# A change to a kernel

A Trainium2 kernel in raw Bass. Each change is traced through the code before it is run; then its result is given, and at the end why.

## The inputs

From the reference program:

~~~python
D_MODEL = 1024
BATCH = 1
SEQ = 512
DEPTH = 1
D_MIX = D_MODEL
DA_HEADS = 4
DA_HEAD_DIM = 64
DA_VAL_DIM = 2 * DA_HEAD_DIM
DA_QK = DA_HEADS * 2 * DA_HEAD_DIM
DA_WIDTH = DA_HEADS * DA_VAL_DIM
ML_HEADS = 4
ML_HEAD_DIM = (D_MIX - DA_WIDTH) // ML_HEADS
ML_WIDTH = ML_HEADS * ML_HEAD_DIM
ML_CONV = 4
ML_CHUNK = 64
IN_SPLITS = (DA_QK, DA_QK, DA_WIDTH, ML_WIDTH, ML_WIDTH, ML_WIDTH, ML_WIDTH, ML_HEADS, ML_HEADS)
N_IN = sum(IN_SPLITS)
MEM_LEN = 256
X_HEADS = 4
X_HEAD_DIM = D_MODEL // X_HEADS
N_GROUPS = 4
EXPERTS_PER_GROUP = 8
N_EXPERTS = N_GROUPS * EXPERTS_PER_GROUP
TOP_K = 2
D_EXPERT = 512
MOE_BLOCK = 128
Q_BLOCK = 128
ROPE_THETA = 10000.0
EPS = 1e-6
DEPTH_2 = 2
N_A = DEPTH_2 // 2
N_B = DEPTH_2 - N_A
CONV_CH = D_MODEL
CONV_W = 3
HEAD_DIM = 64
N_HEADS = D_MODEL // HEAD_DIM
N_KV_HEADS = 4
GROUP = N_HEADS // N_KV_HEADS
WINDOW = 128
BLOCK = 128
ROT_DIM = HEAD_DIM // 4
ROPE_THETA_2 = 500000.0
NEG_INF = -1e30
_drawn_inputs = setup_inputs
def setup_inputs(seed=0):
    out = dict(first_inputs(seed))
    for name, value in second_inputs(seed + 1).items():
        if name != "x":
            out[name + "_2"] = value
    return out
def setup_inputs(seed=0):
    import zlib
    import numpy as np
    out = dict(_drawn_inputs(seed))
    spreads = {}
    factors = {'ml_conv_b': 2.809,
     'ml_norm_g': 2.915,
     'norm_x_g': 4.585,
     'norm_mem_g': 5.724,
     'b_router_group': 3.744,
     'b_router_expert': 4.88,
     'ln_a_2': 2.677,
     'ln_kv_2': 8.0,
     'k_norm_2': 8.0,
     'ln_b_2': 8.0,
     'q_norm_2': 8.0,
     'sinks_2': 64.0}
    for name, (base, spread) in spreads.items():
        noise = np.random.default_rng([zlib.crc32(name.encode()), seed]).standard_normal(out[name].shape)
        drawn = base * np.exp(spread * noise) if base else spread * noise
        out[name] = jnp.asarray(drawn.astype(out[name].dtype))
    for name, factor in factors.items():
        out[name] = (out[name] * factor).astype(out[name].dtype)
    return out
~~~

## The kernel

This version passes the check below. Parts that the changes do not touch are left out, as marked.

~~~python
import math
from contextlib import ExitStack
import numpy as np
import concourse.bass as bass
from concourse import mybir
F32 = mybir.dt.float32
F32R = mybir.dt.float32r
BF16 = mybir.dt.bfloat16
I32 = mybir.dt.int32
U32 = mybir.dt.uint32
ALU = mybir.AluOpType
ACT = mybir.ActivationFunctionType
AX = mybir.AxisListType
P = 128
D = 1024
SEQ = 512
NT = SEQ // P
KD = D // P
MEM = 256
MT = MEM // P
HEADS = 4
DA_DIM = 64
# ... lines 23 to 27 left out
GROUPS = 4
EXPERTS = 32
PER_GROUP = EXPERTS // GROUPS
SLOTS = 64
TILES = SEQ // SLOTS
OVER = 2 * SEQ // SLOTS - 1
ITEMS = EXPERTS + OVER
NOWHERE = 4096.0
WH = 16
# ... lines 37 to 39 left out
CHUNK = 4096
HALF = CHUNK // 2
# ... lines 42 to 45 left out
CONST_AT = {}
# ... lines 47 to 51 left out
def shape_constants():
    c = np.zeros((P, CONST_N), np.float32)
    def put(name, a):
        at, n = CONST_AT[name]
# ... lines 56 to 87 left out
def first_plan():
    plan = [(("x_t", k), "dve") for k in range(KD)]
# ... lines 90 to 119 left out
    for i in range(16 + 2):
        if i < 16:
            plan.append((("xs", i), "act"))
        if i >= 2:
# ... lines 124 to 134 stand in the diff
    for half in range(2):
        for name, by in (("c", "act"), ("u", "dve"), ("z", "act"), ("b", "dve")):
            plan += [((name, j), by) for j in range(4 * half, 4 * half + 4)]
# ... lines 138 to 180 left out
        self.filled = filled
        self.after = after
        self.emptied = of_engine
def number(opened, closed, by, base, act0, dve0):
    assert sorted(map(str, opened)) == sorted(map(str, closed))
    count, emptied = {"act": act0, "dve": dve0}, {}
# ... lines 187 to 189 left out
    filled = {what: base + n + 1 for n, what in enumerate(closed)}
    uses = {}
    for n, what in enumerate(opened):
        last = opened[n - 8] if n >= 8 else None
        after = (by[last], emptied[last]) if last else None
# ... lines 195 to 202 left out
def build(nc, a, out):
# ... lines 204 to 206 left out
    U, act1, dve1 = number(order1, order1, dict(plan1), 0, 0, 0)
    V, _, _ = number(*second_plan(), n1, act1, dve1)
    ctx = ExitStack()
    with ctx:
# ... lines 211 to 213 left out
        def sem(name):
            if name not in sems:
                sems[name] = ctx.enter_context(nc.semaphore(name))
            return sems[name]
# ... lines 218 to 223 left out
        ring = [region(f"ring{i}", CHUNK) for i in range(5)]
        X = sb("X", NT * D)
        XN = region("XN", NT * D)
        HT = region("HT", KD * SEQ)
        A0 = region("A0", KD * SEQ)
        A1 = region("A1", KD * (SEQ + CONV1 - 1))
        B0 = sb("B0", NT * SEQ)
        B1 = sb("B1", NT * HEADS * (P + 1))
        B2 = sb("B2", NT * SEQ)
        E = region("E", NT * SEQ)
# ... lines 234 to 241 left out
        y_dram = nc.dram_tensor("y_dram", (4 * SEQ, 512), F32).ap()
        def const(name, rows=P):
            at, n = CONST_AT[name]
            return cst[0:rows, at:at + n]
        ident = const("ident")
        taken = [0]
        def col(n):
            at = taken[0]
# ... lines 250 to 252 left out
        g_mix, g_x, g_mem, g_ffn, g_a, g_kv, g_b = (col(KD) for _ in range(7))
# ... lines 254 to 258 left out
        router_b = col(GROUPS + EXPERTS)
        k_gain, q_gain, sink, sink_hr, sink_neg = col(WD), col(WD), col(WH), col(WH), col(WH)
        ss, ms, root, rstd = col(80), col(80), col(80), col(80)
# ... lines 262 to 266 left out
        def f3(t, shape, at=0):
            n = int(np.prod(shape))
            v = t[:, at:at + n]
            if len(shape) == 2:
                return v.rearrange("p (a b) -> p a b", a=shape[0])
            return v.rearrange("p (a b c) -> p a b c", a=shape[0], b=shape[1])
        x_rows, xn, hT = f3(X, (NT, D)), f3(XN, (NT, D)), f3(HT, (KD, SEQ))
# ... lines 274 to 283 left out
        yT = f3(XN, (KD, SEQ))
# ... lines 285 to 294 left out
        mem_rows = f3(A1, (MT, D))
        memT, mem_lo = f3(A0, (KD, MEM)), f3(A0, (KD, MEM), KD * MEM)
        lowT = f3(ring[4], (KD, SEQ))
# ... lines 298 to 305 stand in the diff
        xgT = [f3(B0, (4, 2, SLOTS), 512 * b) for b in range(2)]
        gT = [f3(B0, (4, SLOTS), 1024 + 256 * b) for b in range(2)]
        sil = [B1[:, 0:512], B1[:, 512:1024]]
        gg = [B1[:, 1024:1536], B1[:, 1536:2048]]
        tab_w = B2[:, 2 * ITEMS:3 * ITEMS]
        router_w = f3(B2, (KD, GROUPS + EXPERTS), 256)
        sel1h = f3(B2, (2, NT, EXPERTS), 600)
        selb = f3(B2, (NT, EXPERTS), 860)
        rw = B2[:, 1000:2048]
        tab_g, tab_s = ints[:, 0:ITEMS], ints[:, ITEMS:2 * ITEMS]
        idx_g = [ints[:, 2 * ITEMS + q:2 * ITEMS + q + 1] for q in range(4)]
# ... lines 317 to 319 left out
        dve_n, pool_n = [0], [0]
        act_step, dve_step, pool_step = sem("act_step"), sem("dve_step"), sem("pool_step")
        bank_filled = sem("bank_filled")
        emptied = {"act": sem("emptied_by_act"), "dve": sem("emptied_by_dve")}
        def wait_emptied(eng, use):
            eng.wait_ge(emptied[use.by], use.emptied)
        def then_own(eng, ins, step, n):
            n[0] += 1
            ins.then_inc(step, 1)
            eng.wait_ge(step, n[0])
        def w_cols(w, c0, n=512):
            return w.rearrange("(p k) n -> p k n", k=KD)[:, :, c0:c0 + n]
        def w_nat(w, c0, n=512):
            return w.rearrange("(k p) n -> p k n", p=P)[:, :, c0:c0 + n]
        lg = f3(rw, (NT, GROUPS + EXPERTS), 0)
        el = f3(rw, (NT, PER_GROUP), 224)
        dif, pexp = f3(rw, (NT, 8), 256), f3(rw, (NT, 8), 320)
        tmp_g, tmp_e = f3(rw, (NT, GROUPS), 288), f3(rw, (NT, PER_GROUP), 352)
        most_g, most_1, most_2, chosen_g = (rw[:, 160 + NT * n:160 + NT * (n + 1)] for n in range(4))
# ... lines 339 to 349 stand in the diff
        g_fin = B0[:, 0:D]
        cbuf, zbuf = f3(B2, (4, SEQ)), f3(B0, (4, SEQ))
        vbuf = f3(B1, (4, SEQ + CONV2 - 1))
# ... lines 353 to 367 left out
        def add_chunk(name, src, us, last, by_half=True):
            chunk_no[name] = len(chunk_list)
            chunk_list.append((src, us[last].filled, by_half))
# ... lines 371 to 377 left out
        for n in range(2):
            add_chunk(f"xk{n}", w_cols(a["w_xk"][0], 512 * n), U, ("xk", 4 * n + 3))
        for n in range(2):
            add_chunk(f"xv{n}", w_cols(a["w_xv"][0], 512 * n), U, ("xv", n, MT - 1))
# ... lines 382 to 388 stand in the diff
                add_chunk(f"{name}{n}", w_cols(w_a, D * f + 512 * n), V, (name, 4 * n + 3))
        for n in range(2):
            add_chunk(f"wa{n}", w_nat(a["w_out_a_2"][0], 512 * n), V, ("wa", n, 3), n == 0)
# ... lines 392 to 403 left out
        def quarter(g, high):
            at = HALF * (g % 2)
# ... lines 406 to 421 left out
        we_loaded = [[sem(f"we_loaded{b}{j}") for j in range(3)] for b in range(3)]
        def expert_weights(e):
            one = lambda w: w[0, bass.ds(e, 1)]
            return [one(a["w1"]).rearrange("o (h p k) n -> p (o h) (k n)", h=2, p=P),
                    one(a["w3"]).rearrange("o (h p k) n -> p (o h) (k n)", h=2, p=P),
                    one(a["w2"]).rearrange("o (p k) n -> p (o k n)", p=P)]
        def as_expert(t, j):
            return f3(t, (2, 2048)) if j < 2 else t[:, 0:CHUNK]
        def w_slot_as(b, j):
            return as_expert(w_slot[b][j], j)
        block = ctx.enter_context(nc.Block())
        @block.sync
        def _(sp):
# ... lines 435 to 442 left out
            for c in range(first_chunks):
# ... lines 444 to 447 left out
                if c == 0:
                    sp.dma_start(w_gates, w_cols(w_in, 3584, 8)).then_inc(sem("w_gates_loaded"), 16)
                if c == 1:
                    for dst, name, k in ((g_x, "norm_x_g", KD), (g_mem, "norm_mem_g", KD), (g_ffn, "norm_ffn_g", KD),
                                         (g_a, "ln_a_2", KD), (g_b, "ln_b_2", KD)):
                        sp.dma_start(dst, a[name][0].rearrange("(p k) -> p k", k=k)).then_inc(sem("more_loaded"), 16)
                    sp.dma_start(g_kv, a["ln_kv_2"].rearrange("(p k) -> p k", k=KD)).then_inc(sem("more_loaded"), 16)
# ... lines 455 to 458 left out
            for b in range(2):
                for j, src in enumerate(expert_weights(b)):
                    if b == 0 and j == 2:
                        sp.wait_ge(bank_filled, U["mem_t", KD // 2 - 1].filled)
                    elif b == 0:
                        wait_half_read(sp, 2 * chunk_no["xw0"] + 1)
                    else:
                        wait_half_read(sp, 2 * chunk_no["xw1"] + 1)
                    sp.dma_start(w_slot_as(b, j), src).then_inc(we_loaded[b][j], 16)
# ... lines 468 to 474 stand in the diff
            def load_expert(e, slot, before):
                for j, src in enumerate(expert_weights(e)):
# ... lines 477 to 484 stand in the diff
                    load_expert(2 * i + b, 1 - b, 2 * i + b - 1)
            for n, c in enumerate(("u0", "c0")):
                sp.wait_ge(h_done, EXPERTS - 1 + n)
                for h in range(2):
                    load_half(2 * chunk_no[c] + h)
            wait_emptied(sp, U["table",])
            n = sp.value_load(over_n, min_val=0, max_val=OVER)
            with sp.If(n > 0):
                with sp.Fori(0, OVER) as k:
                    sp.wait_ge(sem("y_ready"), k + EXPERTS)
                    e = sp.value_load(over_e[0:1, bass.ds(k, 1)], min_val=0, max_val=EXPERTS - 1)
                    for j, src in enumerate(expert_weights(e)):
                        sp.dma_start(as_expert(over_slot[j], j), src).then_inc(sem("ov_w_loaded"), 16)
            sp.wait_ge(sem("rows_stored"), 1)
            sp.wait_ge(sem("pe_left_experts"), 1)
# ... lines 500 to 517 left out
        def _(pool):
# ... lines 519 to 563 left out
            for t in range(NT):
                pool.dma_start(x_rows[:, t, :], a["x"][0, P * t:P * t + P, :]).then_inc(sem("x_again"), 16)
            low_parts(chunk_no["xk0"], first_chunks)
            pool.wait_ge(bank_filled, U["xs", 15].filled)
            rg = a["w_router_group"][0].rearrange("(p k) n -> p k n", k=KD)
            re = a["w_router_expert"][0].rearrange("(p k) n -> p k n", k=KD)
            pool.dma_start(router_w[:, :, 0:GROUPS], rg).then_inc(sem("router_loaded"), 16)
            pool.dma_start(router_w[:, :, GROUPS:], re).then_inc(sem("router_loaded"), 16)
            for t in range(NT):
# ... lines 573 to 602 stand in the diff
                    b = q % 2
                    if not last:
# ... lines 605 to 616 left out
            with pool.If(n > 0):
                with pool.Fori(1, OVER + 1) as k:
                    index(idx_g[0], tab_g[:, bass.ds(k + (EXPERTS - 1), 1)], sem("ov_gather_idx"), k)
# ... lines 620 to 636 left out
        def _(pe):
            done = [0]
            def fill(us, *what):
                u = us[what]
                assert u.opened == done[0], what
                done[0] += 1
                if u.after:
                    pe.wait_ge(emptied[u.after[0]], u.after[1])
                return bank[u.bank]
            def gemm(o, lhs, rhs, n=KD):
                for k in range(n):
                    last = pe.matmul(o, lhs(k), rhs(k), start=(k == 0), stop=(k == n - 1))
                return last.then_inc(bank_filled, 1)
# ... lines 650 to 654 left out
            def split_gemm(o, lhs, rhs):
                for k in range(KD):
                    last = passes(o, lhs, rhs, k, k == 0, k == KD - 1)
                return last.then_inc(bank_filled, 1)
# ... lines 659 to 663 left out
            def chunk(name):
                c = chunk_no[name]
                wait_split(pe, c, 1)
                return weights(c)
# ... lines 668 to 680 left out
            def to_rows(name, us, fills, hi, lo):
                gemm_by_half(name, us, fills, 512, lambda m, part, k: (hi[:, k, P * m:P * m + P], lo[:, k, P * m:P * m + P]),
                             lambda m, part, k: part(k))
# ... lines 684 to 688 left out
            def turn(us, name, src, ready):
                for k in range(KD):
                    o = fill(us, name, k)
                    for t in range(NT):
                        if k == 0:
                            pe.wait_ge(ready, t + 1)
                        last = pe.transpose(o[:, P * t:P * t + P], src[:, t, k:D:KD], ident)
                    last.then_inc(bank_filled, 1)
# ... lines 697 to 805 left out
            for i in range(16 + 2):
# ... lines 807 to 811 left out
                if i >= 2:
# ... lines 813 to 819 left out
                    if t == NT - 1:
                        wait_emptied(pe, U["xp", j])
                        for d in range(2):
                            c0 = MEM * h + P * d
# ... lines 824 to 846 stand in the diff
            pe.wait_ge(emptied["act"], act1)
            pe.wait_ge(emptied["dve"], dve1)
            h_done, y_done, xg_turned, g_turned = sem("h_done"), sem("y_done"), sem("xg_turned"), sem("g_turned")
# ... lines 850 to 865 left out
            def down(b, slot):
                w = as_expert(slot[2], 2).rearrange("p (k n) -> p k n", k=4)
                for k in range(4):
                    for hf in range(2):
                        last = pe.matmul(bank[6 + b][64 * hf:64 * hf + 64, :], gT[b][:, k, :],
                                         w[:, k, 512 * hf:512 * hf + 512], start=(k == 0), stop=(k == 3),
                                         skip_group_check=True)
# ... lines 873 to 880 left out
            def step_hidden(i, b):
                slot, held = slot_of(i, b)
# ... lines 883 to 886 left out
            def step_down(i, b, first=False):
                e = 2 * i + b
                slot, held = slot_of(i, b)
# ... lines 890 to 1008 left out
            for i in range(16 + 3):
# ... lines 1010 to 1024 left out
                if 2 <= i < 18:
# ... lines 1026 to 1028 left out
                    for kt in window_tiles(j):
                        o = fill(V, "wp", j, kt)
                        for q in range(4):
                            c0 = P * (kt - (nb == 0))
# ... lines 1033 to 1053 left out
        def _(act):
            done = emptied["act"]
            def filled(u):
                act.wait_ge(bank_filled, u.filled)
                return bank[u.bank]
            summed = [0]
            def sums(src, t, c, out_=None):
                n = summed[0]
                summed[0] += 1
                if out_ is None:
# ... lines 1064 to 1071 stand in the diff
                    for h in range(2):
                        high_half(name, h)
            def high_half(name, h):
# ... lines 1075 to 1079 left out
                if name in chunk_gain:
                    gain = chunk_gain[name]
                    for k in range(4):
                        last = act.activation(r32(hi[:, k, :]), raw[:, k, :], ACT.Copy,
                                              scale=gain[:, 4 * h + k:4 * h + k + 1])
# ... lines 1085 to 1092 left out
            act.wait_ge(sem("one_ready"), 1)
            act.activation(root[:, 79:80], ms[:, 79:80], ACT.Sqrt)
# ... lines 1095 to 1101 stand in the diff
                act.activation(r32(hT[:, k, :]), o[:, :], ACT.Copy, scale=g_mix[:, k:k + 1])\
# ... lines 1103 to 1105 left out
                act.activation(r32(hi), lo, ACT.Copy).then_inc(sem("dq_high_ready"), 1)
            high_parts("dk")
            for j in range(HEADS):
                o = filled(U["qk", j])
                act.activation(qkT[:, j, :], o[:, :], ACT.Copy).then_inc(done, 1)
# ... lines 1111 to 1125 left out
            for i in range(16 + 3):
                if i < 16 and i % 4 == 0:
                    high_parts(("mk", "mv", "mo", "wo0")[i // 4])
                if i < 16:
# ... lines 1130 to 1134 left out
                    for m in range(2):
                        c = 2 * (i % 2) + m
                        o = filled(U["ds", i, m])
                        act.activation(e_buf[:, i % 2, m, 0:n], o[:, 0:n], ACT.Exp, bias=neg[:, c:c + 1],
                                       scale=DA_DIM ** -0.5, accum_out=zsum[:, c:c + 1]).then_inc(done, 1)
                    if i < 8:
                        o = filled(U["proj", i])
                        act.activation(mqkT[:, i, :], o[:, :], ACT.Copy).then_inc(done, 1)
                    elif i >= 12:
                        o = filled(U["proj", i])
                        act.activation(moT[:, i - 12, :], o[:, :], ACT.Copy).then_inc(done, 1)
                if i >= 3:
# ... lines 1147 to 1149 left out
                    act.activation(o_rows[:, qb, h, :], o[:, 0:P], ACT.Copy).then_inc(act_step, 1)
                    act.wait_ge(act_step, 2 + j)
                    act.activation(o[:, 0:P], o[:, 0:P], ACT.Square, accum_out=ss[:, 32 + j:33 + j]).then_inc(done, 1)
                if i == 11:
                    act.wait_ge(sem("conv_done"), 8)
# ... lines 1155 to 1161 stand in the diff
                o = filled(U["m_row", h])
                act.wait_ge(sem("diag_ready"), h + 1)
# ... lines 1164 to 1172 left out
                    act.activation(d_buf[:, n % 2, 0:P], arg_diag[:, h % 2, P * kb:P * kb + P], ACT.Exp,
                                   bias=bias).then_inc(sem("d_ready"), 1)
# ... lines 1175 to 1181 stand in the diff
            for m in range(8):
                if m < 4:
                    o = filled(U["y_t", m])
                    act.activation(r32(yT[:, m, :]), o[:, :], ACT.Copy, scale=g_sub_s)\
                       .then_inc(sem("high_ready"), 1)
# ... lines 1187 to 1193 stand in the diff
                sums(x_rows, t, 8 + t)
            act.wait_ge(sem("more_loaded"), 16 * 8)
            for k in range(KD // 2):
                o = filled(U["mem_t", k])
                for kk in range(2):
# ... lines 1199 to 1205 stand in the diff
                    high_parts("xv0")
                o = filled(U["xk", m])
                act.activation(xkT[:, m, :], o[:, 0:MEM], ACT.Copy).then_inc(done, 1)
            high_cols(U, "x1_t", g_x)
            high_parts("xv1")
            for n in range(2):
                if n == 1:
                    high_parts("xq0")
                for t in range(MT):
                    o = filled(U["xv", n, t])
                    act.activation(xv_rows[:, t, 512 * n:512 * n + 512], o[:, :], ACT.Copy).then_inc(done, 1)
            high_parts("xq1")
            for m in range(8):
# ... lines 1219 to 1221 left out
                act.activation(xqT[:, m, :], o[:, :], ACT.Copy).then_inc(done, 1)
            high_parts("xw1")
            for i in range(16 + 2):
# ... lines 1225 to 1232 left out
                if i >= 2 and (i - 2) % NT == NT - 1:
                    for d in range(2):
# ... lines 1235 to 1247 stand in the diff
            def silu(b):
                return act.activation(sil[b][SLOTS:P, :], bank[2 + b][0:SLOTS, :], ACT.Silu)
            def gated_cols(b):
                return act.activation(gT[b], bank[4 + b][:, 0:4 * SLOTS].rearrange("p (k s) -> p k s", k=4), ACT.Copy)
            def pair(i, first=False):
                for b in range(2):
                    e = 2 * i + b
                    act.wait_ge(h_done, e + 1)
# ... lines 1256 to 1259 left out
                    if not first:
                        act.wait_ge(sem("y_done"), e - 1)
# ... lines 1262 to 1265 left out
            act.wait_ge(sem("y_done"), EXPERTS)
            wait_emptied(act, U["table",])
# ... lines 1268 to 1276 left out
            for t in range(NT + 1):
                if t < NT:
                    act.wait_ge(sem("x3_ready"), t + 1)
                    sums(x_rows, t, 16 + t)
# ... lines 1281 to 1287 stand in the diff
                   .then_inc(sem("x4_ready"), 1)
            high_cols(V, "x4_t", g_a)
            for n in range(2):
                js = range(4 * n, 4 * n + 4)
                for j in js:
# ... lines 1293 to 1295 left out
                    act.activation(cbuf[:, j % 4, :], o[:, :], ACT.Copy).then_inc(done, 1)
# ... lines 1297 to 1303 left out
                for j in js:
                    wait_emptied(act, V["b", j])
                    act.activation(r32(yT[:, j, :]), y2_lo[:, j, :], ACT.Copy).then_inc(sem("high_ready"), 1)
                high_parts(("u1", "wa1")[n])
            def high_tile(t):
                for b in range(2):
                    o = filled(V["x5_t", t, b])
                    act.activation(r32(hT[:, 4 * b:4 * b + 4, P * t:P * t + P]),
                                   o[:, :].rearrange("p (k q) -> p k q", k=4), ACT.Copy).then_inc(sem("high_ready"), 1)
# ... lines 1313 to 1319 stand in the diff
                        high_half("kv", t // 2)
            high_half("q0", 0)
            high_tile(NT - 1)
            high_half("q0", 1)
            for t in range(NT):
                o = filled(V["kv", t])
                act.activation(k_rows[:, WKV * t:WKV * t + WKV, :], o[:, 0:256].rearrange("p (g d) -> p g d", g=WKV),
# ... lines 1327 to 1333 stand in the diff
                    o = filled(V["q", n, t])
                    act.wait_ge(sem("sq_used"), NT * n + t + 1)
# ... lines 1336 to 1342 stand in the diff
                act.activation(zT[:, m, :], o[:, :], ACT.Silu).then_inc(done, 1)
            high_half("wb0", 0)
            for p in range(8):
                o = filled(V["q_t", p])
                act.activation(q2T[:, p, :], o[:, :], ACT.Copy).then_inc(done, 1)
# ... lines 1348 to 1351 left out
            def high_of(j):
# ... lines 1353 to 1355 left out
                act.activation(r32(v(yT2)), v(lowT), ACT.Copy).then_inc(sem("high_ready"), 1)
# ... lines 1357 to 1382 left out
        def _(dve):
            done = emptied["dve"]
            def filled(u):
                dve.wait_ge(bank_filled, u.filled)
                return bank[u.bank]
            def own(ins):
                then_own(dve, ins, dve_step, dve_n)
            ss_total, ms_total = [0], [0]
            def rstds(n_sums, spans):
                ss_total[0] += n_sums
                ms_total[0] += 1
                if n_sums:
                    dve.wait_ge(sem("ss_ready"), ss_total[0])
                for c0, c1, width in spans:
                    last = dve.tensor_scalar(ms[:, c0:c1], ss[:, c0:c1], 1.0 / width, EPS, ALU.mult, ALU.add)
                last.then_inc(sem("ms_ready"), 1)
                dve.wait_ge(sem("root_ready"), ms_total[0])
                own(dve.reciprocal(rstd[:, spans[0][0]:spans[-1][1]], root[:, spans[0][0]:spans[-1][1]]))
            def normalise(c0, ready):
                for t in range(NT):
                    dve.tensor_scalar(xn[:, t, :], x_rows[:, t, :], rstd[:, c0 + t:c0 + t + 1], None, ALU.mult)\
                       .then_inc(ready, 1)
# ... lines 1405 to 1587 left out
            def add_rows(us, name):
                for n in range(2):
                    for t in range(NT):
                        o = filled(us[name, n, t])
                        v = x_rows[:, t, 512 * n:512 * n + 512]
                        dve.tensor_tensor(v, o[:, :], v, ALU.add).then_inc(done, 1)
# ... lines 1594 to 1607 left out
            for i in range(16 + 2):
# ... lines 1609 to 1614 left out
                if 1 <= i <= 16:
                    j = i - 1
                    c = j % 8
                    wait_emptied(dve, U["xs", j])
# ... lines 1619 to 1621 left out
                if i >= 2:
# ... lines 1623 to 1629 left out
                    if t == NT - 1:
                        for d in range(2):
                            o = filled(U["xo", h, d])
                            wait_high()
# ... lines 1634 to 1648 stand in the diff
            def columns(n):
                return const("item_row")[:, 0:n].unsqueeze(1).to_broadcast([P, NT, n])
            def first_max(vals, n, most, index, tmp):
# ... lines 1652 to 1656 left out
            first, second = ea[:, 0:NT], ea[:, NT:2 * NT]
# ... lines 1658 to 1668 left out
            own(dve.tensor_tensor(sel8, const("item_row")[:, 0:EXPERTS].unsqueeze(1).to_broadcast([P, 2 * NT, EXPERTS]),
                                  ea.unsqueeze(2).to_broadcast([P, 2 * NT, EXPERTS]), ALU.is_equal))
            dve.tensor_tensor(selb, sel1h[:, 0], sel1h[:, 1], ALU.add).then_inc(sem("chosen_ready"), 1)
            dve.tensor_tensor(dif[:, :, 0:GROUPS], groups, over(most_g, GROUPS), ALU.subtract)
            dve.tensor_tensor(dif[:, :, GROUPS], most_2, most_1, ALU.subtract).then_inc(sem("dif_ready"), 1)
# ... lines 1674 to 1678 left out
            for c in range(2):
                last = dve.tensor_scalar(toks[:, NT * c:NT * c + NT], const("tok_col"), SEQ * c - NOWHERE, None, ALU.add)
            own(last)
            for c in range(2):
# ... lines 1683 to 1709 stand in the diff
            own(dve.tensor_tensor(item, item, ovb, ALU.mult))
            own(dve.tensor_tensor(item, item, ea, ALU.add))
            own(dve.scalar_tensor_tensor(slot, jt, -float(SLOTS), rk, ALU.mult, ALU.add))
            def each(v, n):
                return v.unsqueeze(2).to_broadcast([P, 2 * NT, n])
            dve.tensor_tensor(oh_slot, const("slot_row").unsqueeze(1).to_broadcast([P, 2 * NT, P]), each(slot, P),
# ... lines 1716 to 1724 stand in the diff
                                  ovend[0:1, :].unsqueeze(1).to_broadcast([1, OVER + 1, EXPERTS]), ALU.is_ge))
            own(dve.tensor_reduce(over_row, over_cmp.rearrange("p (k e) -> p k e", e=EXPERTS), AX.X, ALU.add))
# ... lines 1727 to 1730 left out
            dve.tensor_copy(tab_w, o[:, 2 * ITEMS:3 * ITEMS]).then_inc(done, 1)
            wait_emptied(dve, U["table",])
# ... lines 1733 to 1743 left out
                    dve.wait_ge(sem("h_done"), e - 1)
# ... lines 1745 to 1753 left out
                dve.wait_ge(sem("y_done"), e + 1)
# ... lines 1755 to 1802 left out
               .then_inc(sem("ms_ready"), 1)
# ... lines 1804 to 1989 left out
~~~

## The check

Each version is built for the chip and then run in the instruction-level simulator with its race detector on. The run must end, and the outputs must be finite and agree with the reference within bounds. A version can fail by a data race, a semaphore race, a deadlock, NaN or inf, wrong values, a read of memory that it has not written, or a refusal by the build. The simulator fills memory that was never written with NaN and refuses most reads of bytes that still belong to an earlier tile.

## Change 1, to the kernel above

~~~diff
--- before.py
+++ after.py
@@ -124,11 +124,15 @@
             plan.append((("xp", i - 2), "dve"))
             if (i - 2) % NT == NT - 1:
                 plan += [(("xo", (i - 2) // NT, d), "dve") for d in range(2)]
-    plan += [(("xw", n, t), "dve") for n in range(2) for t in range(NT)]
-    plan += [(("x2_t", k), "act" if k % 2 == 0 else "dve") for k in range(KD)]
-    plan += [(("route", t), "dve") for t in range(NT)]
-    plan += [(("rank", t), "dve") for t in range(NT)] + [(("count",), "dve")]
-    plan += [(("table",), "dve")]
+    plan += [(("xw", 0, t), "dve") for t in range(NT)]
+    for t in range(NT + 2):
+        if t < NT:
+            plan.append((("xw", 1, t), "dve"))
+        if t >= 2:
+            plan.append((("route", t - 2), "dve"))
+        if 1 <= t <= NT:
+            plan += [(("x2_t", t - 1, 0), "act"), (("x2_t", t - 1, 1), "dve")]
+    plan += [(("rank",), "dve"), (("table",), "dve")]
     return plan
 def second_plan():
     plan = [(("x4_t", k), "dve") for k in range(KD)]
@@ -298,8 +302,9 @@
         y2_lo = f3(A0, (KD, SEQ))
         xqT, xkT, xv_rows = f3(A0, (KD, SEQ)), f3(B2, (KD, MEM)), f3(B0, (MT, D))
         xe = f3(E, (4, MEM))
+        xn2, spare2 = f3(A0, (NT, D)), f3(B1, (2, D))
         pT = f3(B1, (2, MT, SEQ))
-        w_slot = [[ring[1], ring[3], A1], [ring[0], ring[2], ring[4]], [A0, HT, XN]]
+        w_slot = [[ring[1], ring[3], A1], [ring[0], ring[2], ring[4]], [XN, HT, A0]]
         over_slot = w_slot[2]
         xg = [E[:, 0:512], E[:, 512:1024], B0[:, 1536:2048], B2[:, 1024:1536]]
         y_sb = [E[:, 1024:1536], E[:, 1536:2048]]
@@ -339,11 +344,14 @@
         sel8 = f3(B2, (2 * NT, EXPERTS), 600)
         of_group = f3(E, (NT, GROUPS, PER_GROUP), 1280)
         of_choice, of_choice8 = f3(E, (2, NT, EXPERTS), 1280), f3(E, (2 * NT, EXPERTS), 1280)
-        rk, ovb, ea, slot, item, comb, tokg, toks = (rw[:, 384 + 8 * n:392 + 8 * n] for n in range(8))
+        rk, ovb, ea, slot, item, tokg, toks, comb = (rw[:, 384 + 8 * n:392 + 8 * n] for n in range(8))
+        values = f3(rw, (3, 2 * NT), 424)
         r4b, zg, half5 = (rw[:, 448 + 4 * n:452 + 4 * n] for n in range(3))
         oh_slot, oh_item = f3(B1, (2 * NT, P)), f3(B0, (2 * NT, 3, ITEMS))
         is_item = f3(rw, (2 * NT, ITEMS), 480)
         cnt, nov, ovend, ovbase, zero32 = (E[:, 1024 + EXPERTS * n:1024 + EXPERTS * (n + 1)] for n in range(5))
+        cnt_steps = f3(E, (EXPERTS, TILES - 1), 1536)
+        rk_steps = f3(E, (2 * NT, TILES - 1), 1760)
         over_cmp = E[0:1, 1280:1280 + (OVER + 1) * EXPERTS]
         over_row = E[0:1, 1900:1900 + OVER + 1]
         y_back = [f3(XN if t < 2 else A0, (2, D), 2048 * (t % 2)) for t in range(NT)]
@@ -382,7 +390,7 @@
         for n in range(2):
             add_chunk(f"xq{n}", w_cols(a["w_xq"][0], 512 * n), U, ("xq", 4 * n + 3))
         for n in range(2):
-            add_chunk(f"xw{n}", w_nat(a["w_xo"][0], 512 * n), U, ("xw", n, 3))
+            add_chunk(f"xw{n}", w_nat(a["w_xo"][0], 512 * n), U, ("xw", n, 3), n == 0)
         first_chunks = len(chunk_list)
         for n in range(2):
             for f, name in ((1, "c"), (2, "u"), (3, "z"), (0, "b")):
@@ -468,7 +476,7 @@
             h_done, y_done = sem("h_done"), sem("y_done")
             for j, src in enumerate(expert_weights(2)):
                 if j < 2:
-                    sp.wait_ge(bank_filled, U[(("xs", 15), ("route", NT - 1))[j]].filled)
+                    sp.wait_ge(bank_filled, U[(("xw", 1, NT - 1), ("route", NT - 1))[j]].filled)
                 else:
                     sp.wait_ge(sem("xn_stored"), 16 * 2 * NT)
                 sp.dma_start(w_slot_as(2, j), src).then_inc(we_loaded[2][j], 16)
@@ -477,8 +485,14 @@
                     sp.wait_ge(h_done if j < 2 else y_done, before)
                     sp.wait_ge(we_loaded[1][2], 16)
                     sp.dma_start(w_slot_as(slot, j), src).then_inc(we_loaded[slot][j], 16)
-            load_expert(3, 0, 1)
-            load_expert(4, 1, 2)
+            for held, slot in ((1, 0), (2, 1)):
+                sp.wait_ge(h_done, held)
+                for j in range(2):
+                    sp.wait_ge(we_loaded[1][2], 16)
+                    sp.dma_start(w_slot_as(slot, j), expert_weights(2 + held)[j]).then_inc(we_loaded[slot][j], 16)
+            for held, slot in ((1, 0), (2, 1)):
+                sp.wait_ge(y_done, held)
+                sp.dma_start(w_slot_as(slot, 2), expert_weights(2 + held)[2]).then_inc(we_loaded[slot][2], 16)
             load_expert(5, 0, 4)
             with sp.Fori(3, EXPERTS // 2) as i:
                 for b in range(2):
@@ -573,30 +587,31 @@
                 pool.wait_ge(sem("x2n_ready"), t + 1)
                 for hf in range(2):
                     pool.dma_start(xn_dram[512 * hf + P * t:512 * hf + P * t + P, :],
-                                   xn[:, t, 512 * hf:512 * hf + 512]).then_inc(sem("xn_stored"), 16)
+                                   xn2[:, t, 512 * hf:512 * hf + 512]).then_inc(sem("xn_stored"), 16)
             pool.wait_ge(bank_filled, U["xo", HEADS - 1, 1].filled)
             for b in range(3):
                 then_own(pool, pool.memset(xg[b], 0.0), pool_step, pool_n)
             pool.wait_ge(sem("xn_stored"), 16 * 2 * NT)
             wait_emptied(pool, U["table",])
-            then_own(pool, pool.memset(xg[3], 0.0), pool_step, pool_n)
             xg_turned, y_ready = sem("xg_turned"), sem("y_ready")
-            first_idx, gather_idx, scatter_idx = sem("first_idx"), sem("gather_idx"), sem("scatter_idx")
+            gather_idx, scatter_idx = sem("gather_idx"), sem("scatter_idx")
             def index(dst, src, written, value):
                 pool.tensor_copy(dst, src).then_inc(written, 1)
                 pool.wait_ge(sem("xn_stored"), 16 * 2 * NT)
                 pool.wait_ge(written, value)
-            def gather_rows(q, s="xg_loaded"):
+            def gather_rows(q, s="xg_loaded", at=None):
+                at = idx_g[q] if at is None else at
                 pool.indirect_dma_start(xg[q], None, xn_dram,
-                                        bass.IndirectOffsetOnAxis(ap=idx_g[q].bitcast(U32), axis=0),
+                                        bass.IndirectOffsetOnAxis(ap=at.bitcast(U32), axis=0),
                                         bounds_check=2 * SEQ - 1, oob_is_err=False).then_inc(sem(f"{s}{q}"), 16)
             def scatter_rows(b):
                 pool.indirect_dma_start(y_dram, bass.IndirectOffsetOnAxis(ap=idx_s[b].bitcast(U32), axis=0),
                                         y_sb[b], None, bounds_check=4 * SEQ - 1, oob_is_err=False)\
                     .then_inc(sem(f"y_stored{b}"), 16)
             for q in range(4):
-                index(idx_g[q], tab_g[:, q:q + 1], first_idx, q + 1)
-                gather_rows(q)
+                if q == 3:
+                    then_own(pool, pool.memset(xg[3], 0.0), pool_step, pool_n)
+                gather_rows(q, at=tab_g[:, q:q + 1])
             def four(i, last):
                 for q in range(4):
                     e = 4 * i + q
@@ -824,23 +839,41 @@
                             gemm(fill(U, "xo", h, d)[:, :], lambda k: xv_rows[:, k, c0:c0 + P],
                                  lambda k: pT[:, h % 2, k, :], MT)
             wait_emptied(pe, U["xo", HEADS - 1, 1])
-            for n in range(2):
-                to_rows(f"xw{n}", U, [("xw", n, t) for t in range(NT)], yT, lowT)
-            turn(U, "x2_t", xn, sem("x2n_ready"))
-            wait_emptied(pe, U["x2_t", 6])
-            wait_emptied(pe, U["x2_t", 7])
-            pe.wait_ge(sem("router_loaded"), 32)
-            for t in range(NT):
-                gemm(fill(U, "route", t)[:, 0:GROUPS + EXPERTS], lambda k: hT[:, k, P * t:P * t + P],
-                     lambda k: router_w[:, k, :])
+            to_rows("xw0", U, [("xw", 0, t) for t in range(NT)], yT, lowT)
+            def turn_x2(t):
+                pe.wait_ge(sem("x2n_ready"), t + 1)
+                for b in range(2):
+                    o = fill(U, "x2_t", t, b)
+                    for k in range(4):
+                        last = pe.transpose(o[:, P * k:P * k + P], xn2[:, t, 4 * b + k:D:KD], ident)
+                    last.then_inc(bank_filled, 1)
+            def route(t):
+                o = fill(U, "route", t)
+                for b in range(2):
+                    wait_emptied(pe, U["x2_t", t, b])
+                pe.wait_ge(sem("router_scaled"), 1)
+                gemm(o[:, 0:GROUPS + EXPERTS], lambda k: hT[:, k, P * t:P * t + P], lambda k: router_w[:, k, :])
+            w = chunk("xw1")
+            for t in range(NT + 2):
+                if t < NT:
+                    split_gemm(fill(U, "xw", 1, t)[:, :],
+                               lambda k: (yT[:, k, P * t:P * t + P], lowT[:, k, P * t:P * t + P]), w)
+                if t >= 2:
+                    route(t - 2)
+                if 1 <= t <= NT:
+                    turn_x2(t - 1)
+            o = fill(U, "rank")
             pe.wait_ge(sem("chosen_ready"), 1)
-            for t in range(NT):
-                o = fill(U, "rank", t)
-                for s in range(t + 1):
-                    last = pe.matmul(o[:, 0:EXPERTS], const("ones") if s < t else const("before"), selb[:, s, :],
-                                     start=(s == 0), stop=(s == t))
-                last.then_inc(bank_filled, 1)
-            gemm(fill(U, "count")[:, 0:EXPERTS], lambda k: const("ones"), lambda k: selb[:, k, :], NT)
+            def counted(c0, table, s0, s1, first=False, last=False):
+                return pe.matmul(o[:, c0:c0 + EXPERTS * (s1 - s0)], const(table),
+                                 selb[:, s0:s1, :].rearrange("p t e -> p (t e)"), start=first, stop=last,
+                                 skip_group_check=True)
+            counted(EXPERTS, "ones", 0, 4, first=True)
+            counted(2 * EXPERTS, "ones", 0, 3)
+            counted(3 * EXPERTS, "ones", 0, 2)
+            counted(4 * EXPERTS, "ones", 0, 1)
+            counted(0, "before", 0, 1)
+            counted(EXPERTS, "before", 1, 4, last=True).then_inc(bank_filled, 1)
             o = fill(U, "table")
             pe.wait_ge(sem("onehots_ready"), 1)
             gemm(o[:, 0:3 * ITEMS], lambda s: oh_slot[:, s, :], lambda s: oh_item[:, s].rearrange("p v i -> p (v i)"), 2 * NT)
@@ -1064,8 +1097,10 @@
                     act.wait_ge(sem("ss_ready"), n - 1)
                     out_ = E[:, D * (n % 2):D * (n % 2) + D]
                 act.activation(out_, src[:, t, :], ACT.Square, accum_out=ss[:, c:c + 1]).then_inc(sem("ss_ready"), 1)
-            def roots(n, c0, c1):
-                act.wait_ge(sem("ms_ready"), n)
+            rooted = [0]
+            def roots(c0, c1):
+                rooted[0] += 1
+                act.wait_ge(sem("ms_ready"), rooted[0])
                 act.activation(root[:, c0:c1], ms[:, c0:c1], ACT.Sqrt).then_inc(sem("root_ready"), 1)
             def high_parts(*names):
                 for name in names:
@@ -1095,7 +1130,7 @@
             for t in range(NT):
                 act.wait_ge(sem(f"x_loaded{t}"), 16)
                 sums(x_rows, t, t, xn[:, t, :])
-                roots(1 + t, t, t + 1)
+                roots(t, t + 1)
             act.wait_ge(sem("consts_loaded"), 32)
             for k in range(KD):
                 o = filled(U["x_t", k])
@@ -1155,7 +1190,7 @@
                     for m in range(8):
                         act.activation(mqkT[:, m, :], mqkT[:, m, :], ACT.Silu).then_inc(sem("silu_ready"), 1)
             high_parts("wo1")
-            roots(5, 32, 48)
+            roots(32, 48)
             wait_emptied(act, U["gates_t",])
             act.activation(em, mT, ACT.Exp, scale=-1.0).then_inc(sem("em_ready"), 1)
             for h in range(HEADS):
@@ -1175,7 +1210,7 @@
             wait_emptied(act, U["proj", 15])
             for m in range(HEADS):
                 act.activation(moT[:, m, :], moT[:, m, :], ACT.Sigmoid).then_inc(sem("sig_ready"), 1)
-            roots(6, 48, 64)
+            roots(48, 64)
             act.wait_ge(sem("mem_loaded"), 16)
             for t in range(MT):
                 sums(mem_rows, t, NT + t)
@@ -1187,7 +1222,7 @@
                 else:
                     wait_emptied(act, U["y_t", m])
                     act.activation(r32(yT[:, m, :]), lowT[:, m, :], ACT.Copy).then_inc(sem("high_ready"), 1)
-            roots(7, NT, NT + MT)
+            roots(NT, NT + MT)
             high_parts("xk0")
             for t in range(NT):
                 wait_emptied(act, U["wo", 1, t])
@@ -1199,7 +1234,7 @@
                     last = act.activation(r32(memT[:, 2 * k + kk, :]), o[:, MEM * kk:MEM * kk + MEM], ACT.Copy,
                                           scale=g_mem[:, 2 * k + kk:2 * k + kk + 1])
                 last.then_inc(sem("high_ready"), 1)
-            roots(8, 8, 8 + NT)
+            roots(8, 8 + NT)
             high_parts("xk1")
             for m in range(8):
                 if m == 4:
@@ -1235,13 +1270,16 @@
                         o = filled(U["xo", (i - 2) // NT, d])
                         act.activation(r32(yT[:, 2 * ((i - 2) // NT) + d, :]), o[:, :], ACT.Copy)\
                            .then_inc(sem("high_ready"), 1)
-            for t in range(NT):
-                wait_emptied(act, U["xw", 1, t])
-                sums(x_rows, t, 12 + t)
-            roots(9, 12, 12 + NT)
-            for k in range(0, KD, 2):
-                o = filled(U["x2_t", k])
-                act.activation(hT[:, k, :], o[:, :], ACT.Copy, scale=g_ffn[:, k:k + 1]).then_inc(done, 1)
+            for t in range(NT + 1):
+                if t < NT:
+                    wait_emptied(act, U["xw", 1, t])
+                    sums(x_rows, t, 12 + t, spare2[:, t % 2, :])
+                if t >= 1:
+                    o = filled(U["x2_t", t - 1, 0])
+                    act.activation(hT[:, 0:4, P * t - P:P * t], o[:, :].rearrange("p (k q) -> p k q", k=4), ACT.Copy)\
+                       .then_inc(done, 1)
+                if t < NT:
+                    roots(12 + t, 13 + t)
             act.wait_ge(sem("dif_ready"), 1)
             act.activation(pexp[:, :, 0:GROUPS + 1], dif[:, :, 0:GROUPS + 1], ACT.Exp).then_inc(sem("pexp_ready"), 1)
             h_done, g_turned = sem("h_done"), sem("g_turned")
@@ -1281,7 +1319,7 @@
                 if t >= 1:
                     act.wait_ge(sem("x3g_ready"), t)
                     sums(x_rows, t - 1, 20 + t - 1)
-            roots(10, 16, 16 + 2 * NT)
+            roots(16, 16 + 2 * NT)
             for t in range(NT):
                 act.wait_ge(sem("x4n_ready"), t + 1)
                 act.activation(x_rows[:, t, :], x_rows[:, t, :], ACT.Copy, scale=rstd[:, 16 + t:17 + t])\
@@ -1313,7 +1351,7 @@
             for t in range(NT):
                 wait_emptied(act, V["wa", 1, t])
                 sums(x_rows, t, 24 + t, spare5[:, t % 2, :])
-                roots(11 + t, 24 + t, 25 + t)
+                roots(24 + t, 25 + t)
                 if t >= 1:
                     high_tile(t - 1)
                     if t == 1 or t == 3:
@@ -1327,7 +1365,7 @@
                                ACT.Copy)
                 act.activation(v_rows2[:, t, :], o[:, 256:512], ACT.Copy)
                 act.activation(sq_buf[:, t, 0:256], o[:, 0:256], ACT.Square).then_inc(done, 1)
-            roots(15, 0, 16)
+            roots(0, 16)
             for n in range(2):
                 high_parts(("q1", "zz0")[n])
                 for t in range(NT):
@@ -1336,7 +1374,7 @@
                     act.activation(q_rows[:, t, 512 * n:512 * n + 512], o[:, :], ACT.Copy)
                     act.activation(sq_buf[:, t, :], o[:, :], ACT.Square).then_inc(done, 1)
                     if n == 1:
-                        roots(16 + t, 16 + WH * t, 16 + WH * t + WH)
+                        roots(16 + WH * t, 16 + WH * t + WH)
             high_parts("zz1")
             for m in range(4):
                 o = filled(V["zz", m])
@@ -1634,15 +1672,29 @@
                             dve.tensor_tensor(r32(lowT[:, 2 * h + d, :]), o[:, :], r32_read(yT[:, 2 * h + d, :]),
                                               ALU.subtract)\
                                .then_inc(done, 1)
-            add_rows(U, "xw")
-            rstds(NT, [(12, 12 + NT, D)])
-            normalise(12, sem("x2n_ready"))
-            for k in range(1, KD, 2):
-                o = filled(U["x2_t", k])
-                dve.tensor_scalar(hT[:, k, :], o[:, :], g_ffn[:, k:k + 1], None, ALU.mult).then_inc(done, 1)
+            def add_row(name, n, t):
+                o = filled(U[name, n, t])
+                v = x_rows[:, t, 512 * n:512 * n + 512]
+                dve.tensor_tensor(v, o[:, :], v, ALU.add).then_inc(done, 1)
             for t in range(NT):
-                o = filled(U["route", t])
-                dve.tensor_tensor(lg[:, t, :], o[:, 0:GROUPS + EXPERTS], router_b, ALU.add).then_inc(done, 1)
+                add_row("xw", 0, t)
+            dve.wait_ge(sem("router_loaded"), 32)
+            dve.tensor_tensor(router_w, router_w, g_ffn.unsqueeze(2).to_broadcast([P, KD, GROUPS + EXPERTS]), ALU.mult)\
+               .then_inc(sem("router_scaled"), 1)
+            for t in range(NT + 2):
+                if t < NT:
+                    add_row("xw", 1, t)
+                if t >= 2:
+                    o = filled(U["route", t - 2])
+                    dve.tensor_tensor(lg[:, t - 2, :], o[:, 0:GROUPS + EXPERTS], router_b, ALU.add).then_inc(done, 1)
+                if 1 <= t <= NT:
+                    o = filled(U["x2_t", t - 1, 1])
+                    dve.tensor_copy(hT[:, 4:8, P * t - P:P * t], o[:, :].rearrange("p (k q) -> p k q", k=4))\
+                       .then_inc(done, 1)
+                if t < NT:
+                    rstds(1, [(12 + t, 13 + t, D)])
+                    dve.tensor_scalar(xn2[:, t, :], x_rows[:, t, :], rstd[:, 12 + t:13 + t], None, ALU.mult)\
+                       .then_inc(sem("x2n_ready"), 1)
             wait_emptied(dve, U["route", NT - 1])
             def over(v, n):
                 return v.unsqueeze(2).to_broadcast([P, NT, n])
@@ -1683,27 +1735,25 @@
                 last = dve.tensor_scalar(tokg[:, NT * c:NT * c + NT], const("tok_col"), -NOWHERE, None, ALU.add)
             own(last)
             own(dve.tensor_scalar(half5[:, 0:1], const("half_col"), 0.5, None, ALU.mult))
-            for t in range(NT):
-                o = filled(U["rank", t])
-                dve.tensor_tensor(of_choice[:, :, t, :], o[:, 0:EXPERTS].unsqueeze(1).to_broadcast([P, 2, EXPERTS]),
-                                  sel1h[:, :, t, :], ALU.mult).then_inc(done, 1)
-            wait_emptied(dve, U["rank", NT - 1])
+            o = filled(U["rank",])
+            own(dve.tensor_tensor(of_choice, o[:, 0:NT * EXPERTS].rearrange("p (t e) -> p t e", t=NT).unsqueeze(1)
+                                  .to_broadcast([P, 2, NT, EXPERTS]), sel1h, ALU.mult))
+            dve.tensor_copy(cnt, o[:, NT * EXPERTS:(NT + 1) * EXPERTS]).then_inc(done, 1)
             own(dve.tensor_reduce(rk, of_choice8, AX.X, ALU.add))
-            o = filled(U["count",])
-            dve.tensor_copy(cnt, o[:, 0:EXPERTS]).then_inc(done, 1)
-            wait_emptied(dve, U["count",])
+            wait_emptied(dve, U["rank",])
+            steps = const("item_row")[:, 1:TILES]
+            dve.scalar_tensor_tensor(cnt_steps, cnt.unsqueeze(2).to_broadcast([P, EXPERTS, TILES - 1]), 1.0 / SLOTS,
+                                     steps.unsqueeze(1).to_broadcast([P, EXPERTS, TILES - 1]), ALU.mult, ALU.is_gt)
+            own(dve.scalar_tensor_tensor(rk_steps, rk.unsqueeze(2).to_broadcast([P, 2 * NT, TILES - 1]), 1.0 / SLOTS,
+                                         steps.unsqueeze(1).to_broadcast([P, 2 * NT, TILES - 1]), ALU.mult, ALU.is_ge))
             own(dve.memset(zero32, 0.0))
-            own(dve.tensor_scalar(nov, cnt, float(SLOTS), None, ALU.is_gt))
-            for j in range(2, TILES):
-                own(dve.scalar_tensor_tensor(nov, cnt, float(SLOTS * j), nov, ALU.is_gt, ALU.add))
+            jt = slot
+            own(dve.tensor_reduce(jt, rk_steps, AX.X, ALU.add))
+            own(dve.tensor_reduce(nov, cnt_steps, AX.X, ALU.add))
             own(dve.tensor_tensor_scan(ovend, nov, zero32, 0.0, ALU.add, ALU.add))
             own(dve.tensor_tensor(ovbase, ovend, nov, ALU.subtract))
             own(dve.tensor_tensor(of_choice8, ovbase.unsqueeze(1).to_broadcast([P, 2 * NT, EXPERTS]), sel8, ALU.mult))
             own(dve.tensor_reduce(ovb, of_choice8, AX.X, ALU.add))
-            jt = slot
-            own(dve.tensor_scalar(jt, rk, float(SLOTS), None, ALU.is_ge))
-            for j in range(2, TILES):
-                own(dve.scalar_tensor_tensor(jt, rk, float(SLOTS * j), jt, ALU.is_ge, ALU.add))
             own(dve.tensor_tensor(item, jt, ovb, ALU.add))
             own(dve.scalar_tensor_tensor(item, item, EXPERTS - 1.0, ea, ALU.add, ALU.subtract))
             own(dve.tensor_scalar(ovb, jt, 1.0, None, ALU.min))
@@ -1716,9 +1766,9 @@
                               ALU.is_equal)
             own(dve.tensor_tensor(is_item, const("item_row").unsqueeze(1).to_broadcast([P, 2 * NT, ITEMS]),
                                   each(item, ITEMS), ALU.is_equal))
-            for n, v in enumerate((tokg, toks, comb)):
-                last = dve.tensor_tensor(oh_item[:, :, n, :], is_item, each(v, ITEMS), ALU.mult)
-            last.then_inc(sem("onehots_ready"), 1)
+            dve.tensor_tensor(oh_item, is_item.unsqueeze(2).to_broadcast([P, 2 * NT, 3, ITEMS]),
+                              values.rearrange("p n s -> p s n").unsqueeze(3).to_broadcast([P, 2 * NT, 3, ITEMS]), ALU.mult)\
+               .then_inc(sem("onehots_ready"), 1)
             own(dve.tensor_copy(over_n, ovend[0:1, EXPERTS - 1:EXPERTS]))
             own(dve.tensor_tensor(over_cmp.rearrange("p (k e) -> p k e", e=EXPERTS),
                                   const("item_row", 1)[:, 0:OVER + 1].unsqueeze(2).to_broadcast([1, OVER + 1, EXPERTS]),
~~~

### Trace

**1. Hunks in order, effects only.**
- `first_plan`: xw1, route and x2_t are interleaved; x2_t is now two banks per token tile; four rank fills plus count become one rank.
- Views: `xn2` on A0, `spare2` on B1; slot 2 is now `[XN, HT, A0]`.
- `rw` order changes; `values`, `cnt_steps` and `rk_steps` are new.
- `xw1` gets by_half False.
- SP: expert 2 j=0 waits on xw(1,3); loads for experts 3 and 4 are reordered.
- Pool: stores from `xn2`; first gathers index from `tab_g` directly; memset of xg[3] moves.
- PE: xw1/route/turn pipeline; rank in six matmuls in one bank.
- ACT: `roots` counts for itself; per-tile sums, evacuation and roots.
- DVE: `router_w` scaled by g_ffn; per-tile norm; table arithmetic as broadcasts and reduces; one `oh_item` product.

**2. Bank order.** Number xw(0,0) as a0. Then a4 is xw(1,0); a5 xw(1,1); a6,a7 x2_t tile 0; a8 xw(1,2); a9 route 0; a10,a11 tile 1; a12 xw(1,3); a13 route 1; a14,a15 tile 2; a16 route 2; a17,a18 tile 3; a19 route 3; a20 rank; a21 table. PE runs `if t < NT` xw, `if t >= 2` route, `if 1 <= t <= NT` turn: the same order, so `assert u.opened == done[0]` holds. DVE drains xw, route, x2_t half 1 in each trip, and ACT only half 0, both in plan order.

**3. Can the pipeline lock?** t=0: DVE adds xw(1,0), then `rstds(1, ...)` waits for ACT's sum and root. ACT waits only for that add, sums, then takes roots(12,13). t=1: PE does a5, then waits x2n_ready≥1, which is given. ACT sums row 1, drains a6, then roots(13,14); DVE drains a7 before waiting for that root. PE at t=2 opens a8 after a0 and a9 after a1, and waits for a6 and a7. t=3: a12 needs a4, a14 needs a6. t=4: a17 needs a9, emptied by DVE in its t=2 trip. t=5: route 3 needs a11 and tile 3 drained. Each wait points backward; no cycle.

**4. Root counters.** Calls to `roots` and `rstds` both go from one to four here, so `rooted` and `ms_total` advance together. One later increment, `.then_inc(sem("ms_ready"), 1)`, is handwritten. The line pairing it with root_ready is left out; if it held a literal, it would now be too small. The printed counters all go through `ms_total`, and later calls could agree with `roots(11 + t, ...)` only if that place also advanced the list, so a literal is unlikely. It remains unproved.

**5. A0 as `xn2`.** 4*1024 = 4096 columns, exactly A0. The earlier tenant, xqT, is last read by xs; DVE writes xn2 after xw(1,0) is filled, later in PE order. Expert 2's j=2 load into A0 waits xn_stored 16*8, and before that route 3's fill, which follows every transpose. Both readers are covered.

**6. XN and HT.** Does the XN load hit yT? It waits `U["xw", 1, NT - 1]`, the last matmul using yT. xn is no longer written there. HT waits on route 3, the last hT reader. Slot 1's ring[4] is lowT; its load waits on xw1 with by_half False. The body of wait_half_read is left out; the printed argument matches `wa1`.

**7. `spare2`.** 2048 of B1's 2064 columns. pT is read by xo, already filled. Trip 2 rewrites trip 0's half: DVE waited on ss_ready for trip 0 before the add that ACT waits for. Later oh_slot follows root_ready of trip 3. No unordered pair.

**8. Router.** hT now lacks g_ffn and `router_w` carries it. Both are indexed feature = 8p+k: the transpose takes `4 * b + k:D:KD` and the loader "(p k) n -> p k n". ACT fills planes 0:4 and DVE 4:8 at columns P*t-P:P*t. The in-place scale follows router_loaded≥32; PE waits router_scaled. g_ffn's arrival reaches DVE through ACT's more_loaded wait, high_ready and PE fills. xn_dram still receives unscaled rows, as before.

**9. Rank.** The first matmul, start=True, writes columns 32:160, so blocks 1..4 get s0,s1,s2,s3. The next adds s0,s1,s2 to 2..4, the next s0,s1 to 3..4, the next s0 to 4. `counted(0, "before", 0, 1)` has no start. Does it add stale data? The Trainium skill's PSUM page says first_mm clears the bits of the whole 2 KiB bank in the written quadrants; all 128 partitions are written, so columns 0:32 are overwritten. The last matmul adds before·s1..s3 to blocks 1..3. Block 3 is s0+s1+s2 through ones plus before·s3, and block 4 is the total. These equal the old results.

**10. Table arithmetic.** TILES=8, so steps are 1..7. cnt/64 > j equals cnt > 64j exactly, since 64 is a power of two; likewise is_ge for ranks. cnt_steps is E[1536:1760], rk_steps E[1760:1816], clear of of_choice at 1280:1536. over_cmp ends at 1792 but is written after both reductions are owned. The first stt has no step of its own; the owned one behind it on the same in-order engine completes later. jt aliases slot, which is untouched until the slot formula reads it.

**11. `values`.** tokg is at 424, toks 432, comb 440, ending at 448 where r4b starts. As (3,8) they keep the order tokg, toks, comb. The product has three free dims, 8×3×47: steps 47,0,1 and 1,8,0. The Trainium skill's scalar-operand page gives the tensor-tensor layout three 3-D patterns, so this fits. of_choice likewise has 2×4×32, with only one input in PSUM. oh_item ends at 1128, below xg[2] at 1536.

**12. Pool gathers.** `tab_g[:, q:q + 1]` is int32, a [P,1] column like idx_g in the same tensor; Pool waited for table emptied and xn_stored first. xg[3] overlaps rw, but its memset still follows the table. The first_idx count leaves with its only waits; gather_idx keeps its own numbering.

**13. SP reorder.** Of the weights, h_done 1, h_done 2 and y_done 1 need only those of experts 0 and 1, and y_done 2 also expert 2's j=0 and j=1; SP issues all of these before. The j=2 loads drop the we_loaded[1][2] wait, but SP passed that same value just above. XN and A0 swap roles for overflow weights and y_back; the y_back loads stand behind the wait for PE leaving the experts, and the overflow weight loads behind `y_ready` at `k + EXPERTS`.

**14. Weighing.** No printed line yields a fault. The riskiest new access is the startless write of rank block 0, closed by the bank-wide clear of `first=True`; next is xn2 in A0, closed by the route and xn_stored waits. The residue is the unseen root_ready pairing. The forecast is a pass.

Verdict before the run: it passes the check (chance of passing: 84 in 100).

### Result

The version passed the check. It also gave the right result on a Trainium2 chip.

## Why change 1 passed

A near version produced NaN or inf:

~~~text
NonfiniteError: y_dram has 119808 nan elements, 91.40625%
~~~

From that version to this one:

~~~diff
--- before.py
+++ after.py
@@ -873,5 +873,5 @@
             counted(3 * EXPERTS, "ones", 0, 2)
             counted(4 * EXPERTS, "ones", 0, 1)
-            counted(0, "before", 0, 1, first=True)
+            counted(0, "before", 0, 1)
             counted(EXPERTS, "before", 1, 4, last=True).then_inc(bank_filled, 1)
             o = fill(U, "table")
~~~

The most fragile place is the shared rank bank. `counted(EXPERTS, "ones", 0, 4, first=True)` starts it, three further `ones` matmuls add earlier tiles' counts, `counted(0, "before", 0, 1)` writes columns 0:32, and the last matmul adds `before` terms to columns 32:128.

The deciding rule is on the Trainium skill's PSUM page: a `first_mm` matmul clears the written bits of the whole 2 KiB bank in its quadrants, leaving the data. One start therefore serves all groups. Block 0 finds its bits clear and is overwritten, while blocks 1 to 3 keep theirs set and accumulate.

In the near version the second `first=True` on block 0 clears the bits of blocks 1 to 3 too. The final matmul then overwrites their cross-tile offsets instead of adding. Block 4 keeps the correct total in columns 128:160.

Choices of one expert in different token tiles then can share a rank and a slot. Likely their one-hot products sum in the table, giving wrong or out-of-bounds row numbers, so many result rows are never scattered. The message fits: it counts 119808 NaN elements, 91.40625% of 131072, so it speaks of a part of the 2048 × 512 elements of `y_dram`, and the simulator fills memory never written with NaN. The message does not name the matmul; the one-line difference does.

The trace in hindsight. The forecast was right. Step 9 decided it: it asked whether the startless block 0 adds stale data and closed that with the bank-wide clear. It did not follow the opposite mistake, a second start. Step 13 is false in "XN and A0 swap roles for overflow weights and y_back": only `w_slot[2]`, and with it `over_slot`, swaps; the `y_back` line is unchanged context. Step 4 rested on left-out lines and a guess about a literal root count; the pass leaves no failure from that pairing in this run. Steps 6 and 13 also leaned partly on left-out code. The pass also settles that the three-free-dimension products of step 11 are accepted by the build.

To carry over. When several accumulation groups are open together in one PSUM bank and the same quadrants, list the matmuls in issue order and check that only the first one there starts the bank, since a later start on disjoint columns makes the other groups overwrite their partial sums.
